# A change to a kernel

A Trainium2 kernel in raw Bass. Each change is traced through the code before it is run; then its result is given, and at the end why.

## The inputs

From the reference program:

~~~python
D_MODEL = 1024
BATCH = 1
SEQ = 2048
DEPTH = 1
DEC_BATCH = 8
DEC_SEQ = 4
PAST_LEN = 2048
PAGE_SIZE = 128
W_GROUP = D_MODEL // 4
D_MIX = 4 * W_GROUP
N_HEADS = 4
HEAD_DIM = W_GROUP // N_HEADS
N_IN_COLS = 9 * W_GROUP
CONV_A = 4
CONV_B = 3
RGLRU_C = 8.0
POOL_WINDOWS = (2, 4, 8, 16)
POOL_BUF = max(POOL_WINDOWS) - 1
POOL_GROUP = W_GROUP // len(POOL_WINDOWS)
D_FF = 4 * D_MODEL
Q_BLOCK = 128
SB_BIAS_INIT = -7.0
ALPHA = (2.0 * DEPTH) ** 0.25
BETA = (8.0 * DEPTH) ** -0.25
LN_EPS = 1e-5
kernel_name = "hybrid_parallel_heads_decode_step"
~~~

The reference program's inputs, by name, type and shape:

~~~text
x_prompt: float32 [1, 2048, 1024]
x_sample: float32 [8, 4, 1024]
cache_k: float32 [1, 160, 128, 4, 64]
cache_v: float32 [1, 160, 128, 4, 64]
state_rglru_h: float32 [1, 8, 256]
state_conv_a: float32 [1, 8, 3, 256]
state_conv_b: float32 [1, 8, 2, 256]
state_pool: float32 [1, 8, 15, 256]
page_table: int32 [8, 16]
ln_in_g: float32 [1024]
ln_in_b: float32 [1024]
w_in: float32 [1, 1024, 2304]
conv_a_w: float32 [1, 4, 256]
conv_a_b: float32 [1, 256]
lru_wa: float32 [1, 4, 64, 64]
lru_ba: float32 [1, 256]
lru_wx: float32 [1, 4, 64, 64]
lru_bx: float32 [1, 256]
lru_lambda: float32 [1, 256]
conv_b_w: float32 [1, 3, 256]
sb_bias: float32 [1, 4]
pool_w: float32 [1, 4, 64, 64]
pool_scale: float32 [1, 256]
w_out: float32 [1, 1024, 1024]
ln1_g: float32 [1, 1024]
ln1_b: float32 [1, 1024]
w_ff1: float32 [1, 1024, 4096]
w_ff2: float32 [1, 4096, 1024]
ln2_g: float32 [1, 1024]
ln2_b: float32 [1, 1024]
~~~

## The kernel

This version passes the check below. Parts that the changes do not touch are left out, as marked.

~~~python
from contextlib import ExitStack, contextmanager
import numpy as np
import concourse.bass as bass
from concourse import mybir
F32 = mybir.dt.float32
F32R = mybir.dt.float32r
I32 = mybir.dt.int32
ACT = mybir.ActivationFunctionType
ALU = mybir.AluOpType
P = 128
D = 1024
KT = D // P
# ... lines 13 to 112 left out
SLOT_AT = {}
for _b, _n in enumerate(SHARE):
    for _j in range(_n):
        SLOT_AT[base_of(_b) + 8 + _j] = ALONE + sum(SHARE[:_b]) + _j
ROWS2 = (1, 2, 4, 6)
KORD = (0, 1, 2, 3, 6, 7, 4, 5)
NEED = (4, 8, 12, 16, 16)
GRP = 4
FIN = NC_IN - GRP
P_STEPS = [(p, b) for b in range(NB) for p in range(GRP)]
P_STEPS += [(p, b) for p in range(GRP, FIN) for b in range(NB)]
P_STEPS += [(p, b) for b in range(NB) for p in range(FIN, NC_IN) if b < NB - 1 or p < NC_IN - 2]
N_P = len(P_STEPS)
P_AT = {pb: j for j, pb in enumerate(P_STEPS)}
FIN_AT = P_AT[FIN, 0]
STG = 4
STORES = [16 * len(range(u, N_P, STG)) for u in range(STG)]
PORD = [(XA, 0), (GA, 0), (XA, 1), (GA, 1), (XB, 0), (GC, 0), (GB, 0), (XP, 0), (XB, 1), (GC, 1), (GB, 1), (XP, 1)] + [
    (g, c) for g in (K, Q, V) for c in (0, 1)]
P_OF = {gc: p for p, gc in enumerate(PORD)}
A_AT = {21 + 3 * n: n for n in range(2 * NB)}
B_AT = {j: n for n, j in enumerate((37, 40, 43, 46, 49, 55, 57, 59, 61, 63))}
D_AT = {j: n for n, j in enumerate((50, 52, 54, 56, 58, 60, 62, 64, 66, 68))}
SPLIT = {16: 4, 17: 5, 24: 6, 29: 7, 34: 8, 39: 9, 44: 10, 49: 11, 54: 12, 59: 13, 64: 14, 66: 15, 67: 16, 69: 17, 84: 18, 86: 19}
SLOT_OF = {14: 0, 15: 3, 16: 2, 17: 1, 18: 2, 19: 0}
FREED = {4: 0, 5: 1, 14: 12, 15: 3, 16: 2, 17: 13, 18: 16, 19: 14}
A_IN = [16 * (2 * (n // 2 + 1) + 2 * len([m for m in range(n % 2, n + 1, 2) if m % NB == NB - 1])) for n in range(2 * NB)]
B_IN = [16 * (3 * (n + 1) + (n + 1) // NB) for n in range(2 * NB)]
D_IN = [16 * (n // 2 + 1 + 2 * len([m for m in range(n % 2, n + 1, 2) if m % NB == NB - 1])) for n in range(2 * NB)]
LASTW = SEQ - (NB - 1) * BLK
SUNITS = 2 * 4 * DECB
K_AT, V_AT = 10, 33
def p_slot(p):
    return p if p < GRP else SLOT_OF.get(p, p % 2)
def last_p_step(p):
    return P_AT[p, NB - 1] if (p, NB - 1) in P_AT else P_AT[p, NB - 2]
def freed_by(p):
    return FREED.get(p, p - 2)
def p_taus(j, half):
    tau = 2 * (j - 78) + 1 + half
    return [tau] if 0 <= tau < ALONE else []
V_AT_STEP = {78: 0, 81: 1, 83: 2}
V_AT_SLOT = {24: 3, 40: 4, 60: 5, 80: 6, 110: 7}
def v_made(h, a):
    return 2 * a + h // 2
def v_tiles_done(tau):
    return len(V_AT_STEP) + len([t for t in V_AT_SLOT if t < tau])
TOPS = [t for t in range(N_UNITS) if SETS[t // 4][0] == SETS[t // 4][2]]
def last_bank(half, m):
    if half == 0:
        return (N_P + N_STEPS - 3 + m) % 3
    return last_bank(0, m - 1) if m else 3
def unit(t):
    v, i = divmod(t, 4)
    c, h, a = SETS[v]
    return v, i, CHW if a < c else (i + 1) * P, a == c
def build(nc, x_all, w_all, pvec, lnp, rows2, gates_a, gates_x, poolw, sbh, sbr, masks, ident_d, ck, cv, ptab,
          st_h, st_a, st_b, st_p, y_out, kv_out, so_out):
    ctx = ExitStack()
    with ctx:
        def sb(name, shape, dt=F32, stack=ctx):
            return stack.enter_context(nc.sbuf_tensor(name, shape, dt))
        def sem(name):
            return ctx.enter_context(nc.semaphore(name))
        proj_d = nc.dram_tensor("proj_scratch", (NC_IN, P, TOK), F32, kind="Internal").ap()
        x1_d = nc.dram_tensor("x1_scratch", (KT, P, TOK), F32, kind="Internal").ap()
        vt_d = nc.dram_tensor("v_scratch", (CH, 2, P, 2, 4 * P), F32, kind="Internal").ap()
        y_d = nc.dram_tensor("mixed_scratch", (KT, P, TOK), F32, kind="Internal").ap()
        PS = ctx.enter_context(nc.psum_tensor("PS", [P, 8, 512], F32))
        ident = sb("ident", [P, P])
        raw = sb("w_raw", [P, 2, KT * P])
        wh = sb("w_hi", [P, 2, KT * P], F32R)
        wl = sb("w_lo", [P, 2, KT * P], F32R)
        pv = sb("pv", [P, 2, NPV])
        ln_gb = sb("ln_gb", [P, 4, KT])
        mask = sb("mask", [P, DECT + 32])
        hs = sb("hs", [P, 2, DECB])
        bias_h = sb("bias_h", [P, NH + 1])
        nbias_h = sb("nbias_h", [P, NH + 1])
        bn = sb("bn", [P, 4, 2, 6])
        mv = sb("mv", [P, 4, 2])
        var = sb("var", [P, 4])
        std = sb("std", [P, 4])
        rstd = sb("rstd", [P, 4])
        nmr = sb("nmr", [P, 4])
        gsel = sb("gsel", [P, 2, 3, P])
        lam = sb("lam", [P, 2, 8])
        so = sb("so", [P, 2, SO_N])
        bmask = sb("bmask", [P, DECB, DECT])
        with ExitStack() as e1:
            xlate = sb("x_late", [P, NB - 2, 2, KT, BLK], F32R, e1)
            stage = sb("stage", [P, STG, BLK], F32, e1)
            xearly = sb("x_early", [P, 2, 2, KT, BLK], F32R, e1)
            with ExitStack() as f:
                whp = [sb("w_hi_2", [P, KT * P], F32R, f)]
                wlp = [sb("w_lo_2", [P, KT * P], F32R, f)]
                whp.append(sb("w_hi_3", [P, KT * P], F32R, f))
                wlp.append(sb("w_lo_3", [P, KT * P], F32R, f))
                rows_a = sb("rows_a", [P, NR, D], F32, f)
                xf = sb("x_full", [P, 4, BLK], F32, f)
            with ExitStack() as f:
                ax = sb("a_x", [P, 2, LASTW + BUFA + DECB * (BUFA + DECT)], F32, f)
                ag = sb("a_gate", [P, 2, BLK], F32, f)
                axc = sb("a_conv", [P, 2, BLK], F32, f)
                ar = sb("a_r", [P, BLK], F32, f)
                ai = sb("a_i", [P, BLK], F32, f)
                aq = sb("a_root", [P, BLK], F32, f)
                at = sb("a_t", [P, BLK], F32, f)
                ah_ = sb("a_state", [P, 2, BLK], F32, f)
                bx = sb("b_x", [P, BUFB + BLK], F32, f)
                bc = sb("b_c", [P, BUFB + BLK], F32, f)
                bg = sb("b_gate", [P, BLK], F32, f)
                bu = sb("b_u", [P, LASTW + BUFB + DECB * (BUFB + DECT)], F32, f)
                bo = sb("b_out", [P, BLK], F32, f)
                dx = sb("d_x", [P, 2, LASTW + BUFP + DECB * (BUFP + DECT)], F32, f)
                d1 = sb("d_sum_a", [P, LASTW + BUFP + DECB * (BUFP + DECT)], F32, f)
                d2 = sb("d_sum_b", [P, LASTW + BUFP + DECB * (BUFP + DECT)], F32, f)
                d5 = sb("d_mean", [P, BLK], F32, f)
                d6 = sb("d_out", [P, BLK], F32, f)
        with ExitStack() as e1:
            sb("x2_and_x3", [P, 2, 2, KT, BLK], F32, e1)
            rows_b = sb("rows_b", [P, NR, D], F32, e1)
            sb("behind_rows_b", [P, P], F32, e1)
            xf2 = sb("x_full_2", [P, 4, BLK], F32, e1)
        def x_hi(b):
            return xearly[:, b, 0, :, :] if b < 2 else xlate[:, b - 2, 0, :, :]
        def x_lo(b):
            return xearly[:, b, 1, :, :] if b < 2 else xlate[:, b - 2, 1, :, :]
        def x_full(b, k, n=1):
            t = xf2 if b < NB - 1 and k >= 4 else xf
            return t[:, k % 4:k % 4 + n, :] if n > 1 else t[:, k % 4, :]
        def x_rows(b):
            return rows_b if b % 2 else rows_a
        def wp_hi(p):
            if p >= NC_IN:
                return w_hi(p - NC_IN)
            return wh[:, p_slot(p), :] if p_slot(p) < 2 else whp[p_slot(p) - 2][:, :]
        def wp_lo(p):
            if p >= NC_IN:
                return w_lo(p - NC_IN)
            return wl[:, p_slot(p), :] if p_slot(p) < 2 else wlp[p_slot(p) - 2][:, :]
        with ExitStack() as e:
            ah = sb("a_hi", [P, KT, BLK], F32R, e)
# ... lines 256 to 261 stand in the diff
            ptb = sb("ptb", [1, DECB * NPG], I32, e)
            sb("behind_ptb", [P, 2 * BLK - P], F32, e)
            with ExitStack() as e4:
                khl = sb("k_hi_lo", [P, 2, 2, CHW], F32R, e4)
                vmk = sb("v_made", [P, 2, 4, P], F32R, e4)
                vhl = sb("v_hi_lo", [P, 4, P], F32R, e4)
                qs = sb("q_hi_lo", [P, 2, CHW], F32R, e4)
                nP = sb("n_prompt", [P, 5, CHW + 1], F32, e4)
                sP = sb("s_prompt", [P, 3, CHW], F32, e4)
                wth = sb("wT_hi", [P, 4, CHW], F32R, e4)
                wtl = sb("wT_lo", [P, 4, CHW], F32R, e4)
            with ExitStack() as e4:
                ghl = sb("pages_hi_lo", [P, 2, 2, 4 * 2 * P], F32R, e4)
                sS = sb("s_sample", [P, PAST + SMP], F32, e4)
                kqs = sb("qkv_sample", [P, 6, SMP], F32, e4)
                knw = sb("k_new_hi_lo", [P, 2, 2, SMP], F32R, e4)
                vnw = sb("v_new_hi_lo", [SMP, 2, 2 * P], F32R, e4)
                wnw = sb("w_new_hi_lo", [SMP, DECB, 32], F32R, e4)
                sel = sb("row_pairs", [P, 2, 4, 8], F32, e4)
                ycs = sb("ycs", [P, 2, SMP], F32, e4)
                with ExitStack() as e5:
                    nS = sb("n_sample", [P, PAST + SMP + 1], F32, e5)
                    qw = sb("q_windows", [P, 2368], F32R, e5)
                    zS = sb("z_sample", [P, CHW], F32, e5)
                    with ExitStack() as e6:
                        zlow = sb("z_low_part", [P, CHW], F32, e6)
                    with ExitStack() as e6:
                        qn = sb("q_new_hi_lo", [P, 2, 2, P], F32R, e6)
                with ExitStack() as e5:
                    wsp = sb("wT_sample", [P, NPG, DECB, 32], F32R, e5)
                    yrow = sb("y_rows", [P, 2, 2 * P], F32, e5)
            sb("x0_and_x1", [P, 2, 2, KT, BLK], F32, e)
            whc = sb("w_hi_c", [P, KT * P], F32R, e)
            wlc = sb("w_lo_c", [P, KT * P], F32R, e)
            gb2 = sb("gb2", [P, 2, D], F32, e)
            kst = sb("k_rows", [P, CHW], F32, e)
            qst = sb("q_rows", [P, CHW], F32, e)
            ytm = sb("y_low_part", [HD, CHW], F32, e)
            ych = sb("y_head", [HD, CHW], F32, e)
            with ExitStack() as e3:
                nat3 = sb("nat3", [P, NR, D], F32, e3)
            with ExitStack() as e3:
                pg = sb("pages", [P, RING, 4 * 2 * P], F32, e3)
            with ExitStack() as e3:
                yin = sb("y_block", [P, KT, BLK], F32, e3)
        def w_hi(n):
            return wh[:, n % 3 - 1, :] if n % 3 else whc[:, :]
        def w_lo(n):
            return wl[:, n % 3 - 1, :] if n % 3 else wlc[:, :]
        s_const = sem("const_in")
        s_raw = [sem("raw_in0"), sem("raw_in1")]
        s_wh, s_wl = sem("w_hi_made"), sem("w_lo_made")
        s_xin, s_t1st = [sem("xin_in_a"), sem("xin_in_b")], [sem(f"x1_stored{n}") for n in range(4)]
        s_ve, s_std, s_nmr = sem("var_made"), sem("std_made"), sem("nmr_made")
        s_nat, s_natv = sem("tile_normalised"), sem("tile_normalised_by_vector")
        s_root = sem("root_tried")
        s_xr0 = [sem(f"first_rows_in{n}") for n in range(NR)]
        s_bt = sem("back_transposed")
        s_xh, s_xl = sem("x_hi_made"), sem("x_lo_made")
        s_pst, s_ev1 = sem("proj_step_done"), sem("proj_evacuated")
        s_stg = [sem(f"stage_stored{n}") for n in range(STG)]
        s_act, s_dve = sem("act_own"), sem("dve_own")
        s_ain = [sem("a_inputs_in0"), sem("a_inputs_in1")]
        s_bin = sem("b_inputs_in")
        s_din = [sem("d_inputs_in0"), sem("d_inputs_in1")]
        s_hin = sem("lru_states_in")
        s_mzero = sem("gate_weights_zeroed")
        s_axc, s_agp, s_agev, s_aact, s_amade = sem("a_conv_made"), sem("a_gates_done"), sem("a_gates_evacuated"), sem("a_act_done"), sem("ya_made")
        s_bmade = sem("yb_made")
        s_dmean, s_dgp, s_dev = sem("d_mean_made"), sem("d_product_done"), sem("yd_made")
        s_mst = [sem("ya_stored"), sem("yb_stored"), sem("yd_stored")]
        s_lam = sem("lambda_step")
        s_sodone = sem("states_collected")
        s_bm = sem("bmask_made")
        s_pt = sem("page_table_in")
        s_kqs = sem("sample_qkv_in")
        s_qn = sem("q_new_split")
        s_qw, s_kn, s_nm = sem("q_windows_made"), sem("k_new_split"), sem("new_masked")
        s_vnt, s_vnh, s_vnl = sem("v_new_transposed"), sem("v_new_hi_made"), sem("v_new_lo_made")
        s_pg = [sem(f"pages_in{n}") for n in range(RING)]
# ... lines 342 to 414 left out
        def _(sp):
# ... lines 416 to 440 left out
            const(ident[:, :], ident_d)
# ... lines 442 to 604 left out
            for n in range(N_STEPS):
# ... lines 606 to 623 left out
                if b >= 1 and r - 1 in ROWS2:
                    store_row(b - 1, ROWS2.index(r - 1))
# ... lines 626 to 646 left out
        def _(pe):
            def turn_back(b, k):
# ... lines 649 to 653 left out
                for j in range(NR):
                    ins = pe.transpose(PS[:, 4 + k % 4, j * ROW:(j + 1) * ROW], x_rows(b)[0:ROW, j, k * P:(k + 1) * P],
                                       ident[0:ROW, 0:ROW])
# ... lines 657 to 713 left out
            def turn(t):
# ... lines 715 to 718 left out
                for j in range(w // P):
                    ins = pe.transpose(PS[:, 5 + 2 * (t % 2), j * P:(j + 1) * P], sP[:, t % 3, j * P:(j + 1) * P], ident[:, :])
                ins.then_inc(s_tr, 1)
            def turn_v(m):
# ... lines 723 to 725 left out
                for j in range(4):
                    ins = pe.transpose(PS[:, 4, j * P:(j + 1) * P], vmk[:, 0, j, :].bitcast(F32), ident[:, :])
# ... lines 728 to 754 left out
            def sample_new():
                pe.wait_ge(s_kqs, 96)
                for hp in range(2):
                    ins = pe.transpose(PS[0:SMP, 4, hp * P:(hp + 1) * P], kqs[:, 4 + hp, :], ident[:, :])
# ... lines 759 to 768 left out
            def sample_turn(u):
# ... lines 770 to 774 left out
                for hp in range(2):
                    for g in range(4):
                        ins = pe.transpose(PS[:, 4 + 2 * (u % 2) + hp, g * P:(g + 1) * P],
                                           pg[:, u % RING, g * 2 * P + hp * P:g * 2 * P + (hp + 1) * P], ident[:, :])
# ... lines 779 to 791 left out
            def sample_w_turn(k):
# ... lines 793 to 797 left out
                if k == 0:
                    pe.transpose(PS[0:SMP, 5, 0:P], sS[:, PAST:PAST + SMP], ident[:, :])
                for j in range(4):
                    t = 4 * (3 - k) + j
                    ins = pe.transpose(PS[:, 4 + 2 * (k % 2), j * P:(j + 1) * P], sS[:, t * P:(t + 1) * P], ident[:, :])
# ... lines 803 to 912 left out
            def forward(src, e, j, lnb):
                for k in range(KT):
                    bank = 4 + 2 * (j % 2) + k // 4
                    ins = pe.transpose(PS[0:ROW, bank, (k % 4) * P:(k % 4 + 1) * P], src[:, k, j * ROW:(j + 1) * ROW], ident[:, :])
                ins.then_inc(s_ft, 1)
            def first_half(src):
                for j in range(NR):
                    for k in range(4):
                        ins = pe.transpose(PS[0:ROW, 4 + j, k * P:(k + 1) * P], src[:, k, j * ROW:(j + 1) * ROW], ident[:, :])
                    ins.then_inc(s_fh, 1)
            def second_half(src, done, js=range(NR)):
                for j in js:
                    pe.wait_ge(s_fc, done + j + 1)
                    for k in range(4):
                        ins = pe.transpose(PS[0:ROW, 4 + j, k * P:(k + 1) * P], src[:, 4 + k, j * ROW:(j + 1) * ROW], ident[:, :])
# ... lines 928 to 936 left out
            def norm1_back(b, ks):
                for k in ks:
# ... lines 939 to 945 left out
                    for j in range(NR):
                        ins = pe.transpose(PS[:, 4 + k % 4, j * ROW:(j + 1) * ROW], nat3[0:ROW, j, k * P:(k + 1) * P],
                                           ident[0:ROW, 0:ROW])
# ... lines 949 to 967 left out
            for n in range(N_STEPS):
# ... lines 969 to 978 left out
                if b >= 0:
# ... lines 980 to 988 left out
                    if b >= 1 and r in ROWS2:
                        norm2_row(b - 1, ROWS2.index(r))
# ... lines 991 to 1007 left out
        def _(act):
# ... lines 1009 to 1019 left out
                act.wait_ge(s_ve, b + 1)
                act.activation(std[0:ROW, :], var[0:ROW, :], ACT.Sqrt).then_inc(s_std, 1)
            def block_norm(b):
                act.wait_ge(s_nmr, b + 1)
                for j in (0, 2):
                    row = x_rows(b)[0:ROW, j, :]
                    act.activation(row, row, ACT.Identity, bias=nmr[0:ROW, j:j + 1], scale=rstd[0:ROW, j:j + 1]).then_inc(s_nat, 2)
            def block_back(b, ks):
                for k in ks:
                    if k % 2 == 0:
                        act.wait_ge(s_bt, b * KT + k + 1)
                        place_free(act, s_xl, b, k)
                        act.activation(x_full(b, k), PS[:, 4 + k % 4, 0:BLK], ACT.Identity, bias=ln_gb[:, 1, k:k + 1],
                                       scale=ln_gb[:, 0, k:k + 1]).then_inc(s_xfa, 1)
                        wait_apart(act, s_xfa, b * 4 + k // 2 + 1)
                    else:
                        act.wait_ge(s_xfd, b * 4 + k // 2 + 1)
                    act.activation(x_hi(b)[:, k, :], x_full(b, k), ACT.Copy).then_inc(s_xh, 1)
            def put_out(j):
                act.wait_ge(s_pst, j + 1)
                if j >= STG:
                    act.wait_ge(s_stg[j % STG], 16 * (j // STG))
                act.activation(stage[:, j % STG, :], PS[:, j % 3, 0:BLK], ACT.Copy).then_inc(s_ev1, 1)
            act.wait_ge(s_mzero, 1)
            act.activation(std[0:ROW, :], gsel[0:ROW, 0, 0, 0:NR], ACT.Sqrt).then_inc(s_root, 1)
            wait_apart(act, s_root, 1)
            block_std(0)
            block_norm(0)
            split_hi(0)
            act.wait_ge(s_const, 32)
            block_back(0, range(KT))
            split_hi(1)
            put_out(0)
            split_hi(2)
            put_out(1)
            split_hi(3)
            block_std(1)
            block_norm(1)
            put_out(2)
            block_back(1, range(KT))
            for b in range(1, NB - 1):
                j = b * GRP
                put_out(j - 1)
                put_out(j)
                block_std(b + 1)
                block_norm(b + 1)
                put_out(j + 1)
                block_back(b + 1, range(4))
                put_out(j + 2)
                block_back(b + 1, range(4, KT))
            put_out((NB - 1) * GRP - 1)
            def a_act(n):
                c, b = divmod(n, NB)
                if n:
                    act.wait_ge(s_amade, n)
                act.wait_ge(s_agp, 2 * n + 1)
                act.activation(ar[:, :], PS[:, 6, 0:BLK], ACT.Sigmoid, bias=pv[:, c, PBA:PBA + 1]).then_inc(s_agev, 1)
                act.wait_ge(s_agp, 2 * n + 2)
                act.activation(ai[:, :], PS[:, 7, 0:BLK], ACT.Sigmoid, bias=pv[:, c, PBX:PBX + 1]).then_inc(s_agev, 1)
                wait_apart(act, s_agev, 2 * n + 1)
                act.activation(at[:, :], ar[:, :], ACT.Exp, scale=lam[:, c, 2:3])
                own.op(act.activation(ar[:, :], ar[:, :], ACT.Tanh, scale=lam[:, c, 7:8]))
                act.activation(aq[:, :], ar[:, :], ACT.Sqrt)
                act.wait_ge(s_ain[n % 2], A_IN[n])
                act.activation(ag[:, n % 2, :], ag[:, n % 2, :], ACT.Gelu_apprx_tanh).then_inc(s_aact, 1)
            def d_act(n):
                act.wait_ge(s_dgp, n + 1)
                if n:
                    act.wait_ge(s_mst[2], 16 * n)
                act.activation(d6[:, :], PS[:, 5, 0:BLK], ACT.Copy, bias=0.0, scale=pv[:, n // NB, PSC:PSC + 1]).then_inc(s_dev, 1)
            def round_q(w):
                act.wait_ge(s_qin, 32 * (w + 1))
                if w >= 2:
                    act.wait_ge(s_z, 4 * FIRST[w - 1])
                act.activation(qs[:, w % 2, :], qst[:, :], ACT.Copy).then_inc(s_qhi, 1)
            def round_k(v):
                act.wait_ge(s_kin2, 32 * (v + 1))
                if v >= 2:
                    act.wait_ge(s_z, 4 * (v - 1))
                act.activation(khl[:, v % 2, 0, :], kst[:, :], ACT.Copy).then_inc(s_khi, 1)
# ... lines 1100 to 1105 stand in the diff
                act.wait_ge(s_z, t + 1)
                if t == 0:
                    act.wait_ge(s_pst, P_AT[NC_IN - 1, 1] + 1)
                if t >= 3:
                    act.wait_ge(s_tr, t - 2)
                act.activation(sP[:, t % 3, 0:w], PS[:, 6, 0:w], ACT.Sigmoid, scale=HD ** -0.5, bias=bias_h[:, h:h + 1])
                if t >= 5:
                    act.wait_ge(s_w, t - 4)
                    act.wait_ge(s_car, t)
                act.activation(nP[:, t % 5, 0:w], PS[:, 6, 0:w], ACT.Sigmoid, scale=-HD ** -0.5, bias=nbias_h[:, h:h + 1]).then_inc(s_sn, 1)
            def round_w(t):
                v, i, w, top = unit(t)
                act.wait_ge(s_tr, t + 1)
                if i == 0 and v:
                    act.wait_ge(s_av, v)
                nj = w // P
                act.activation(wth[:, 0:nj, i * P:(i + 1) * P], PS[:, 5 + 2 * (t % 2), 0:w].rearrange("p (j q) -> p j q", q=P),
                               ACT.Copy).then_inc(s_wth, 1)
            def low_part(w):
                act.wait_ge(s_av, FINAL[w] + 1)
                if w:
                    act.wait_ge(s_yc, w)
                act.activation(ytm[:, :], PS[HD:P, 3, :], ACT.Copy).then_inc(s_ylow, 1)
            def attention(tau):
                if 2 <= tau < N_UNITS + 2:
                    round_w(tau - 2)
                if tau < N_UNITS:
                    sigmoids(tau)
                if tau % 4 == 1 and (tau + 3) // 4 in FIRST:
                    round_q(FIRST.index((tau + 3) // 4))
                if tau % 4 == 2 and (tau + 2) // 4 < N_SETS:
                    round_k((tau + 2) // 4)
                if tau in V_AT_SLOT:
                    round_v(V_AT_SLOT[tau])
                if tau % 4 == 2 and (tau - 6) // 4 in FINAL:
                    low_part(FINAL.index((tau - 6) // 4))
            def hi_ahead(n):
                if n >= N_STEPS:
                    return
                if n >= 3:
                    act.wait_ge(s_step, n - 2)
                act.wait_ge(s_raw[n % 2], 16 * (NC_IN // 2 + 1 + n // 2))
                act.activation(w_hi(n), raw[:, n % 2, :], ACT.Copy).then_inc(s_wh, 1)
            def hidden(n):
                kind, b, q, i = step_at(n)
                f = b * FT + q * KT + i
                act.wait_ge(s_step, n + 1)
                if f >= 2:
                    act.wait_ge(s_hl, f - 1)
                if f == 0:
                    act.wait_ge(s_late, 32)
                act.activation(hf[:, f % 2, :], PS[:, (N_P + n) % 3, 0:BLK], ACT.Relu).then_inc(s_r, 1)
                wait_apart(act, s_r, f + 1)
                act.activation(hf[:, f % 2, :], hf[:, f % 2, :], ACT.Square).then_inc(s_hf, 1)
                wait_apart(act, s_hf, f + 1)
                act.activation(hh[:, i, :], hf[:, f % 2, :], ACT.Copy).then_inc(s_hh, 1)
            def late_out(i):
                act.wait_ge(s_step, KT + i + 1)
                act.activation(stage[:, i, :], PS[:, (N_P + KT + i) % 3, 0:BLK], ACT.Copy).then_inc(s_lev, 1)
            def split_y(b, g):
                k = KORD[2 * g]
                act.wait_ge(s_yin2 if k == 4 else s_yin, 16 * (b + 1) if k == 4 else 32 * (b + 1))
                if b:
                    if g < 3:
                        act.wait_ge(s_afree, (b - 1) * 3 + g + 1)
                    else:
                        act.wait_ge(s_step, base_of(b - 1) + 56)
                act.activation(ah[:, k:k + 2, :], yin[:, k:k + 2, :], ACT.Copy).then_inc(s_yh, 1)
            def row_std(e):
                j = e % NR
                act.wait_ge(s_ve, NB + e + 1)
                act.activation(std[0:ROW, j:j + 1], var[0:ROW, j:j + 1], ACT.Sqrt).then_inc(s_std, 1)
            def row_norm(e, n1):
                j = e % NR
                act.wait_ge(s_nmr, NB + n1 + 1)
                bank = 4 + 2 * (j % 2)
                if j == 0:
                    act.wait_ge(s_yl, (n1 // NR + 1) * 4)
                norm(PS[0:ROW, bank:bank + 2, :].rearrange("p a b -> p (a b)"), nat3[0:ROW, j, :], j, j)
            def half_copies(done):
# ... lines 1186 to 1191 left out
                act.wait_ge(s_nmr, NB + n1 + NR)
                for j in range(NR):
                    norm(PS[0:ROW, 4 + j, :], nat3[0:ROW, j, 512:D], j, j)
            def norm1_rows(b, js):
                e = NR * max(0, 2 * b - 1)
                for j in js:
                    row_std(e + j)
                for j in js:
                    row_norm(e + j, b * NR + j)
            def norm1_back(b, ks):
                for k in ks:
                    if k % 2 == 0:
                        act.wait_ge(s_bt, (NB + b) * KT + k + 1)
                        act.activation(xr[:, k, :], PS[:, 4 + k % 4, 0:BLK], ACT.Identity, bias=ln_gb[:, 3, k:k + 1],
                                       scale=ln_gb[:, 2, k:k + 1]).then_inc(s_xfa, 1)
                        wait_apart(act, s_xfa, XFB + b * 4 + k // 2 + 1)
                    else:
                        act.wait_ge(s_xfd, XFB + b * 4 + k // 2 + 1)
                    act.activation(ah[:, k, :], xr[:, k, :], ACT.Copy).then_inc(s_xh, 1)
            def norm2_std(b, j):
                row_std(NR * min(2 * b + 2, 2 * NB - 1) + j)
            def z_low(e):
                act.wait_ge(s_used, 4 * e - 4)
                act.wait_ge(s_zadd, e)
                half = e % 2
                act.activation(zlow[HD * half:HD * half + HD, :], PS[HD - HD * half:P - HD * half, 3, :], ACT.Copy).then_inc(s_zlow, 1)
            def sample_sigmoids(c):
                act.wait_ge(s_zadd, 2 if c < 0 else 4 + 2 * c)
                cols = slice(PAST, PAST + SMP) if c < 0 else slice(c * CHW, (c + 1) * CHW)
                w = SMP if c < 0 else CHW
                act.activation(sS[:, cols], zS[:, 0:w], ACT.Sigmoid, bias=bias_h[:, NH:NH + 1], scale=HD ** -0.5)
                act.activation(nS[:, cols], zS[:, 0:w], ACT.Sigmoid, bias=nbias_h[:, NH:NH + 1], scale=-HD ** -0.5).then_inc(s_sns, 1)
            def pages_hi(u):
                if u < 32:
                    act.wait_ge(s_ktr, u + 1)
                    src = PS[:, 4 + 2 * (u % 2):6 + 2 * (u % 2), :].rearrange("p a b -> p (a b)")
                else:
                    act.wait_ge(s_pg[u % RING], 64 * (u // RING + 1))
                    src = pg[:, u % RING, :]
                if u >= 2:
                    act.wait_ge(s_used, u - 1)
                act.activation(ghl[:, u % 2, 0, :], src, ACT.Copy).then_inc(s_ghi, 1)
            def sample_w_hi(k):
                act.wait_ge(s_wsT, k + 1)
                if k == 0:
                    act.activation(wnw[:, :, 0:16], PS[0:SMP, 5, 0:P].rearrange("p (b r) -> p b r", r=16), ACT.Copy)
                t = 4 * (3 - k)
                act.activation(wsp[:, t:t + 4, :, 0:16], PS[:, 4 + 2 * (k % 2), :].rearrange("p (j b r) -> p j b r", b=DECB, r=16),
                               ACT.Copy).then_inc(s_wsh, 1)
            def sample_rows(b):
                act.wait_ge(s_vac, b + 1)
                act.activation(yrow[32 * (b % 4):32 * (b % 4) + 32, b // 4, :], PS[0:32, 3 + 3 * (b % 2), 0:2 * P], ACT.Copy).then_inc(s_yrow, 1)
            def sample(r):
                if r == K_AT - 1:
                    act.wait_ge(s_vnt, 1)
                    act.activation(vnw[:, 0, :], PS[0:SMP, 4, 0:2 * P], ACT.Copy).then_inc(s_vnh, 1)
                if r == K_AT:
                    sample_sigmoids(-1)
                for u in range(2 * (r - K_AT), 2 * (r - K_AT) + 2):
                    if 0 <= u < 32:
                        pages_hi(u)
                if r - K_AT >= 2 and (r - K_AT - 2) % 2 == 0 and (r - K_AT - 2) // 2 < 8:
                    z_low(2 + (r - K_AT - 2) // 2)
                if r - K_AT >= 5 and (r - K_AT - 5) % 4 == 0 and (r - K_AT - 5) // 4 < 4:
                    sample_sigmoids((r - K_AT - 5) // 4)
                if 0 <= r - (K_AT + 19) < 4:
                    sample_w_hi(r - (K_AT + 19))
                for m in range(2 * (r - V_AT), 2 * (r - V_AT) + 2):
                    if 0 <= m < 32:
                        pages_hi(32 + m)
                if r - V_AT >= 2 and (r - V_AT - 2) % 2 == 0 and (r - V_AT - 2) // 2 < DECB:
                    sample_rows((r - V_AT - 2) // 2)
            for j in range((NB - 1) * GRP, N_P):
                if j == NB * GRP:
                    act.wait_ge(s_const, CONST_ALL)
                    act.wait_ge(s_lam, 1)
                    own.up(act.activation(lam[:, :, 1], lam[:, :, 0], ACT.Exp, scale=-1.0))
                    act.wait_ge(s_lam, 2)
                    own.up(act.activation(lam[:, :, 3], lam[:, :, 2], ACT.Ln))
                    act.wait_ge(s_lam, 3)
# ... lines 1272 to 1277 stand in the diff
                    for tau in p_taus(j, half):
                        attention(tau)
                put_out(j)
                if j in SPLIT:
                    split_hi(SPLIT[j])
                if j >= N_P - 3:
                    split_y(0, j - (N_P - 3))
                if j in A_AT:
                    a_act(A_AT[j])
                if j - 1 in D_AT:
                    d_act(D_AT[j - 1])
            hi_ahead(2)
            split_y(0, 3)
            for n in range(N_STEPS + 1):
                b, r = divmod(n - PRE, STEPS_B)
                if 0 <= b < NB - 1 and r == 56:
                    split_y(b + 1, 3)
                if n and step_at(n - 1)[0] == "up":
                    hidden(n - 1)
                if n and step_at(n - 1)[0] == "late":
                    late_out(n - 1 - KT)
                if b == 3:
                    sample(r)
                if n:
                    hi_ahead(n + 2)
                if n in SLOT_AT:
                    attention(SLOT_AT[n])
                b, r = divmod(n - PRE, STEPS_B)
                if n == KT - 3:
                    act.wait_ge(s_yl, 4)
                    half_copies(0)
                    act.activation(std[0:ROW, :], ident[0:ROW, 0:NR], ACT.Sqrt).then_inc(s_root, 1)
                    wait_apart(act, s_root, 2)
                if n == KT:
                    half_norms(0, 0)
                if n == KT + 1:
# ... lines 1314 to 1319 stand in the diff
                if b >= 0 and n < N_STEPS:
                    if b < NB - 1 and r == 55:
                        for g in range(3):
                            split_y(b + 1, g)
                    if b < NB - 1 and r in (65, 67):
                        norm1_rows(b + 1, (r - 65, r - 64))
                    if b < NB - 1 and r in (69, 70, 71):
                        norm1_back(b + 1, (2 * r - 138, 2 * r - 137))
                    if b >= 1 and r == 0:
# ... lines 1329 to 1334 stand in the diff
        @block.vector
        def _(dve):
            own = Tally(dve, s_dve)
            def split_lo(p):
                dve.wait_ge(s_wh, p + 1)
                dve.tensor_tensor(wp_lo(p), raw[:, p % 2, :], wp_hi(p).bitcast(F32), ALU.subtract).then_inc(s_wl, 1)
            def block_var(b):
                if b:
                    dve.wait_ge(s_xin[b % 2], 16 * NR * (b // 2 + b % 2))
                for j in range(NR):
                    if b == 0:
                        dve.wait_ge(s_xr0[j], 16)
                    for h in range(2):
                        ins = dve.bn_stats(bn[0:ROW, j, h, :], x_rows(b)[0:ROW, j, h * 512:(h + 1) * 512])
                own.up(ins)
                own.sync()
                if b:
                    dve.wait_ge(s_nmr, b)
                for j in range(NR):
                    ins = dve.bn_aggr(mv[0:ROW, j, :], bn[0:ROW, j, :, :])
                own.up(ins)
                own.sync()
                if b:
                    dve.wait_ge(s_std, b)
                dve.tensor_scalar(var[0:ROW, :], mv[0:ROW, :, 1], EPS, None, ALU.add).then_inc(s_ve, 1)
            def block_nmr(b):
                dve.wait_ge(s_std, b + 1)
                if b:
                    dve.wait_ge(s_nat, NR * b)
                own.up(dve.reciprocal(rstd[0:ROW, :], std[0:ROW, :]))
                own.sync()
                dve.scalar_tensor_tensor(out=nmr[0:ROW, :], in0=mv[0:ROW, :, 0], scalar=-1.0, in1=rstd[0:ROW, :], op0=ALU.mult,
                                         op1=ALU.mult).then_inc(s_nmr, 1)
                dve.wait_ge(s_nmr, b + 1)
                for j in (1, 3):
                    row = x_rows(b)[0:ROW, j, :]
                    dve.tensor_scalar(row, row, rstd[0:ROW, j:j + 1], nmr[0:ROW, j:j + 1], ALU.mult, ALU.add).then_inc(s_natv, 1)
            def block_back(b, ks):
                for k in ks:
                    if k % 2:
                        dve.wait_ge(s_bt, b * KT + k + 1)
                        place_free(dve, s_xh, b, k)
                        dve.tensor_scalar(x_full(b, k), PS[:, 4 + k % 4, 0:BLK], ln_gb[:, 0, k:k + 1], ln_gb[:, 1, k:k + 1],
                                          ALU.mult, ALU.add).then_inc(s_xfd, 1)
                        for d in (k - 1, k):
                            dve.wait_ge(s_xh, b * KT + d + 1)
                            dve.tensor_tensor(x_lo(b)[:, d, :], x_full(b, d), x_hi(b)[:, d, :].bitcast(F32), ALU.subtract).then_inc(s_xl, 1)
            dve.memset(gsel[:, :, :, :], 0.0).then_inc(s_mzero, 1)
            block_var(0)
            block_nmr(0)
            split_lo(0)
            dve.wait_ge(s_const, 32)
            block_back(0, range(KT))
            split_lo(1)
            split_lo(2)
            block_var(1)
            block_nmr(1)
            split_lo(3)
            for b in range(NB - 1):
                if b:
                    block_nmr(b + 1)
                block_back(b + 1, range(KT))
                if b + 2 < NB:
                    block_var(b + 2)
            def op(ins):
                own.up(ins)
                own.sync()
            split_lo(4)
            split_lo(5)
            dve.wait_ge(s_const, CONST_ALL)
            for m in s_t1st:
                dve.wait_ge(m, 16 * NB)
            op(dve.tensor_scalar(nbias_h[:, :], bias_h[:, :], -1.0, None, ALU.mult))
            for b in range(DECB):
                ins = dve.tensor_copy(bmask[:, b, :], mask[:, 0:DECT])
            ins.then_inc(s_bm, 1)
            L = lambda n: lam[:, :, n]
            lamv = pv[:, :, PLAM]
            op(dve.tensor_scalar(L(4), lamv, -1.0, None, ALU.mult))
            dve.tensor_tensor(L(0), lamv, L(4), ALU.max).then_inc(s_lam, 1)
# ... lines 1415 to 1721 left out
            def sample_new(part):
# ... lines 1723 to 1751 left out
                if part == 3:
# ... lines 1753 to 1755 left out
                    ones = ident[:, :].rearrange("p (b h q s) -> p h q b s", b=4, h=2, q=2)
# ... lines 1757 to 1851 left out
            for n in range(N_STEPS + 1):
# ... lines 1853 to 1881 left out
                if b >= 0 and n < N_STEPS:
# ... lines 1883 to 1891 left out
                    if b >= 1 and r in ROWS2:
                        norm2_row(b - 1, ROWS2.index(r))
# ... lines 1894 to 2058 left out
~~~

## The check

Each version is built for the chip and then run in the instruction-level simulator with its race detector on. The run must end, and the outputs must be finite and agree with the reference within bounds. A version can fail by a data race, a semaphore race, a deadlock, NaN or inf, wrong values, a read of memory that it has not written, or a refusal by the build. The simulator fills memory that was never written with NaN and refuses most reads of bytes that still belong to an earlier tile. The race detector takes semaphore waits and drains, with what follows from them, as order. Queue order serves between TensorE's matmuls and transposes, except in the row-tile case below; on another engine it does not order a compute instruction's write after an earlier compute instruction's read, whatever the distance. It also counts as data races, when nothing orders them, two engines on one PSUM bank and 32-partition quadrant, reads included; two matmuls from different row tiles of one tiling mode into one bank and quadrant; and two Pool instructions in which different Q7 cores both read or both write the same 16 partitions, the cores being counted from each operand's start partition. A wait on an engine's compute instruction covers its earlier compute instructions. Most reads of SBUF or PSUM bytes last written under another tensor's name are refused, padding included.

## Change 1, to the kernel above

~~~diff
--- before.py
+++ after.py
@@ -256,6 +256,7 @@
             al = sb("a_lo", [P, KT, BLK], F32R, e)
             xr = sb("x_residual", [P, KT, BLK], F32, e)
             acc = sb("mlp_sum", [P, KT, BLK], F32, e)
+            tried = sb("sigmoid_tried", [P, 8], F32, e)
             hh = sb("h_hi", [P, KT, BLK], F32R, e)
             hl = sb("h_lo", [P, KT, BLK], F32R, e)
             hf = sb("h_full", [P, 2, BLK], F32, e)
@@ -1100,6 +1101,8 @@
             def round_v(m):
                 act.wait_ge(s_vtr, m + 1)
                 act.activation(vmk[:, :, :, 0:HD], PS[:, 4, :].rearrange("p (j h d) -> p h j d", h=2, d=HD), ACT.Copy).then_inc(s_vhi, 1)
+            def load_sigmoid(i):
+                act.activation(tried[:, i:i + 1], ident[:, i:i + 1], ACT.Sigmoid)
             def sigmoids(t):
                 v, i, w, top = unit(t)
                 c, h, a = SETS[v]
@@ -1272,6 +1275,7 @@
                 if j == FIN_AT + 7:
                     round_q(0)
                     round_k(0)
+                    load_sigmoid(0)
                 for half in range(2):
                     if half and j in V_AT_STEP:
                         round_v(V_AT_STEP[j])
@@ -1314,6 +1318,7 @@
                     norm1_back(0, range(4))
                 if n == PRE:
                     norm1_back(0, range(4, KT))
+                    load_sigmoid(1)
                 if n == N_STEPS - 3:
                     act.wait_ge(s_out, 16 * NR * (NB - 1))
                     half_copies(NR)
@@ -1329,6 +1334,8 @@
                         norm1_back(b, (6, 7))
                     if b >= 1 and r in ROWS2:
                         norm2_std(b - 1, ROWS2.index(r))
+                        if r == ROWS2[-1]:
+                            load_sigmoid(1 + b)
             for js in ((0, 1), (2, 3)):
                 act.wait_ge(s_ve, NB + NR * (2 * NB - 1) + js[1] + 1)
                 act.activation(std[0:ROW, js[0]:js[1] + 1], var[0:ROW, js[0]:js[1] + 1], ACT.Sqrt).then_inc(s_std, 2)
~~~

### Trace

1. Hunks in the diff's order.
   - Hunk 1: `tried = sb("sigmoid_tried", [P, 8], F32, e)`, 32 bytes per partition, between `acc` and `hh` on stack `e`. Everything later on that stack moves up.
   - Hunk 2: `load_sigmoid(i)`, a ScalarE Sigmoid from `ident` column i into `tried` column i. It has no wait and no increment.
   - Hunk 3: `load_sigmoid(0)` at `j == FIN_AT + 7`, after `round_k(0)`.
   - Hunk 4: `load_sigmoid(1)` at `n == PRE`.
   - Hunk 5: `load_sigmoid(1 + b)` at r = 6 for b >= 1.

2. Sizes. The token count is 2048 + 8*4 = 2080. `A_AT` runs over `range(2 * NB)` and `B_AT` holds ten entries, so NB = 5 and BLK = 416. One [KT, BLK] float32 buffer takes 8*416*4 = 13312 bytes. NC_IN is 2304/128 = 18, so FIN = 14 and FIN_AT = 14*5 = 70. The last group holds 20 - 2 = 18 steps, so N_P = 88.

3. Layout of `e1`, measured from its base, which stack `e` shares once `e1` has closed. `x_late` has 3*2*13312 = 79872 bytes, `stage` ends at 86528, `x_early` ends at 139776, and then come the `f` buffers. In `e`, `ah`, `al`, `xr` and `acc` take 0 to 53248, so `tried` is at 53248 to 53280. Block 4 of x is `xlate[:, 2, 0]`, whose offset is 2*26624 = 53248. The new tensor therefore lies on the first eight columns of `x_hi(4)[:, 0, :]`.

4. Is block 4 finished when the first write comes? Hunk 3 runs at j = 77, after `put_out(76)`. The final `P_STEPS` list goes by block: b = 0 is 70..73, b = 1 is 74..77, b = 2 is 78..81, b = 3 is 82..85. Block 4 has p = 14 and 15 at steps 86 and 87. It is thus still to be multiplied, and p = 16, 17 of that block come later still, in the "late" steps. `x_hi(4)` was filled by `block_back(4, ...)` far earlier, and no printed line writes it again.

5. Is that write ordered with the read at step 86, or is it a race? Projection banks rotate as `PS[:, j % 3, ...]`, and `put_out(77)` and later ones stand behind `load_sigmoid(0)` on ScalarE. Step 86 uses bank 2, last emptied by `put_out(83)`; the PE's wait for that is in left-out lines, but reuse of the bank requires it. The rules let a wait on an engine's compute instruction cover its earlier compute instructions, so the write at j = 77 comes before the read. The earlier reads of block 4 end at step 69, and ScalarE has waited for `s_pst` 77. This pair is ordered on both sides.

6. What does step 86 find? Column 0 of k = 0 in `x_hi(4)` was last written under the name `sigmoid_tried`, 4 bytes on each of 128 partitions. Step 86 reads it as the x operand under the name `x_late`. The check refuses most reads of bytes last written under another tensor's name. That read happens on every schedule.

7. The shift. Before the change, `hh` and `hl` ended at 79872, `hf` at 83200, `ptb` at 83712 and `behind_ptb` at 86528, exactly where `x_early` starts. `w_hi_c` then lay exactly on `w_hi_2` at 139776, and `w_lo_c` on `w_lo_2`. Now `w_hi_c` is 139808..143904 and `w_lo_c` is 143904..148000, while `w_hi_3` begins at 147968. The last 32 bytes of `w_lo_c` fall on the first of `w_hi_3`.

8. Does anything protect them? p = 15 sits in slot 3 and is needed until step 87. p = 18 is split at j = 84, with `FREED[18]` = 16, whose last step is `P_AT[16, 3]` = 84. `split_lo` waits only for `s_wh`. ScalarE's split follows `put_out(84)`, while step 87 needs bank 0 only from `put_out(84)`. No printed line orders VectorE's write of `w_lo_c` with the PE's read at 87, so a second fault, a race or a foreign read, appears there. It comes after step 86.

9. Remaining places. `khl`, `vmk`, `vhl` and `qs` occupy 18432 bytes from the old `x_early` start, all in block 0's part; 32 more stay inside its 26624, and block 0 is done by step 73. The attention set is about 51220 of 53248 bytes, so it still fits. `load_sigmoid` operands are legal: SBUF to SBUF, and `ident` is loaded, since ScalarE has passed `act.wait_ge(s_const, CONST_ALL)` at j = NB * GRP = 20. Indices at hunk 5 are 2..5, below 8. The space total cannot be formed, as RING and NPV are left out.

10. Weighing. The foreign bytes in `x_hi(4)` are met at step 86 whatever the timing, ahead of the weight overlap at step 87. The forecast is a refused read of another tensor's bytes; a race report from step 8's overlap is the less likely alternative.

Verdict before the run: it reads memory that it has not written, or goes out of bounds (chance of passing: 3 in 100).

### Result

The version read memory that it had not written, or went out of bounds.

~~~text
RuntimeError: Attempt to read data for sbuf tensor x_late (id: 26) accessed memory that's potentially conflicting with
  - sigmoid_tried (line 174, 
~~~

## Trying a fix

Step 6 found this fault: `x_late` is the tensor read, `sigmoid_tried` the conflicting one; the message breaks off after "line 174,". This repair is to give `tried` bytes of its own and also restore the offsets of step 7. Allocating it on `ctx`, after `bmask`, does both.

~~~diff
--- before.py
+++ after.py
@@ -200,4 +200,5 @@
         so = sb("so", [P, 2, SO_N])
         bmask = sb("bmask", [P, DECB, DECT])
+        tried = sb("sigmoid_tried", [P, 8])
         with ExitStack() as e1:
             xlate = sb("x_late", [P, NB - 2, 2, KT, BLK], F32R, e1)
@@ -257,5 +258,4 @@
             xr = sb("x_residual", [P, KT, BLK], F32, e)
             acc = sb("mlp_sum", [P, KT, BLK], F32, e)
-            tried = sb("sigmoid_tried", [P, 8], F32, e)
             hh = sb("h_hi", [P, KT, BLK], F32R, e)
             hl = sb("h_lo", [P, KT, BLK], F32R, e)
~~~

On `ctx` no other tensor shares the 32 bytes, and `e1` and `e` move up together, so `w_lo_c` again ends where `w_hi_3` begins. The new risk is space: `e1` grows by 32 bytes too, but `e` already carried them in the failing version, which was built, and likely sets the peak. The five Sigmoids write separate columns and read `ident` after its wait, so a hidden ordering fault is unlikely. Chance of passing: 93 in 100.

The patched version passed the check.

The run confirms the patched layout under the check; it was not run on a chip. The patch cures the fault and gives up no part of the change, only 32 bytes per partition kept for the whole kernel. Any place on `ctx` before the first `e1` would do. "The five Sigmoids" is wrong: indices 0 to 5 make six. That `e` "likely sets the peak" guesses at left-out sizes.

## Why change 1 failed

The rule is the check's: most reads of bytes last written under another tensor's name are refused. Before the change, no ScalarE write to `e` came among the last projection steps at block 4's address, and `behind_ptb` held the later offsets in place. A chip would be harmed (not run): in 128 of one token's x values the high part is physically replaced by sigmoids of `ident` column 0, giving wrong projections for that token.

The trace in hindsight. The forecast was right, and by the true cause. Step 3 decided it, by putting `tried` and `x_hi(4)` at one address; steps 4 and 6 added that block 4 is still needed.

Step 5 rests on a left-out wait of the PE, inferred from bank reuse; step 4's remark on the "late" steps also leans on left-out lines. The failing run settles the foreign read alone. The overlap of `w_lo_c` with `w_hi_3` in steps 7 and 8 was not reached by it; the patched version does not have it, because both stacks move together.

To carry over. When a small buffer is inserted into one of two allocation stacks that share addresses by hand-matched offsets, compute which tensor of the other stack lies under it and under every buffer it shifts, and find the last read of those bytes against the first new write.
